# A change to a kernel

A Trainium2 kernel in raw Bass. Each change is traced through the code before it is run; then its result is given, and at the end why.

## The inputs

From the reference program:

~~~python
D_MODEL = 1024
BATCH = 1
SEQ = 1024
DEPTH = 2
DEC_BATCH = 8
DEC_SEQ = 4
PAST_LEN = 2048
PAGE_SIZE = 128
N_EVEN = (DEPTH + 1) // 2
N_ODD = DEPTH // 2
W_CONV = D_MODEL // 2
CONV_WIDTH = 31
N_HEADS = 8
HEAD_DIM = 64
KV_HEADS = 2
GROUP = N_HEADS // KV_HEADS
W_ATTN = N_HEADS * HEAD_DIM
KV_W = 2 * KV_HEADS * HEAD_DIM
CMP_STRIDE = 16
CMP_BLOCK = 2 * CMP_STRIDE
SEL_BLOCK = 64
N_SEL = 16
WINDOW = 512
Q_BLOCK = 128
W_POOL = D_MODEL
POOL_WINDOWS = (2, 4, 8, 16)
N_POOL_GROUPS = 4
POOL_GROUP_W = W_POOL // N_POOL_GROUPS
POOL_MAX = 16
LN_EPS = 1e-5
NEG_INF = -1e30
SEL_FORCE = 1e9
DEEPNORM_ALPHA = (2 * DEPTH) ** 0.25
DEEPNORM_BETA = (8 * DEPTH) ** -0.25
EVEN_SPLITS = (W_CONV, W_CONV, W_CONV, W_ATTN, KV_W, KV_W, KV_W, 3 * N_HEADS, W_ATTN)
E_IN = 3 * W_CONV + 2 * W_ATTN + 3 * KV_W + 3 * N_HEADS
kernel_name = 'hybrid_conv_nsa_pool_decoder_step'
~~~

The reference program's inputs, by name, type and shape:

~~~text
x_prompt: float32 [1, 1024, 1024]
x_sample: float32 [8, 4, 1024]
cache_kv_cmp: float32 [1, 160, 128, 2, 2, 64]
cache_kv_sel: float32 [1, 160, 128, 2, 2, 64]
state_win_kv: float32 [1, 8, 512, 2, 2, 64]
state_conv: float32 [1, 8, 30, 512]
state_pool: float32 [1, 8, 15, 1024]
page_table: int32 [8, 16]
w_in_even: float32 [1, 1024, 3352]
w_cmp: float32 [1, 32, 2, 2, 64]
conv_w: float32 [1, 31, 512]
conv_b: float32 [1, 512]
conv_ln_g: float32 [1, 512]
conv_ln_b: float32 [1, 512]
w_out_even: float32 [1, 1024, 1024]
w_in_odd: float32 [1, 1024, 2048]
w_pool_grp: float32 [1, 4, 256, 256]
pool_scale: float32 [1, 1024]
w_out_odd: float32 [1, 1024, 1024]
ln_g: float32 [2, 1024]
ln_b: float32 [2, 1024]
~~~

## The kernel

This version passes the check below. Parts that the changes do not touch are left out, as marked.

~~~python
from contextlib import ExitStack
import numpy as np
import concourse.bass as bass
from concourse import mybir
F32 = mybir.dt.float32
F32R = mybir.dt.float32r
BF16 = mybir.dt.bfloat16
I32 = mybir.dt.int32
ALU = mybir.AluOpType
ACT = mybir.ActivationFunctionType
AX = mybir.AxisListType.X
P = 128
D = 1024
# ... lines 14 to 18 left out
KT = D // P
# ... lines 20 to 22 left out
HD = 64
# ... lines 24 to 38 left out
SCALE = HD ** -0.5
# ... lines 40 to 51 left out
cp_after = {x: n + 1 for n, x in enumerate(CP_STEPS)}
# ... lines 53 to 56 left out
def ntok(tt):
    return min(P, T - tt * P)
def program(nc, x_prompt, x_sample, cache_kv_cmp, cache_kv_sel, state_win_kv, state_conv, state_pool, page_table,
            w_in_even, w_cmp, conv_w, conv_b, conv_ln_g, conv_ln_b, w_out_even, w_in_odd, w_pool_grp, pool_scale,
            w_out_odd, ln_g, ln_b, y_prompt, y_sample, o_kvc_p, o_kvs_p, o_win_p, o_conv_p, o_pool_p,
            o_kvc_s, o_kvs_s, o_win_s, o_conv_s, o_pool_s):
    ctx = ExitStack()
    with ctx:
# ... lines 65 to 67 left out
        def at(name, shape, dt, off):
            return nc.alloc_sbuf_tensor_at(name, shape, dt, offset=base + off)
        def sems(*names):
            return [ctx.enter_context(nc.semaphore(n)) for n in names]
        dram = lambda name, shape, dt=F32: nc.dram_tensor(name, shape, dt, kind="Internal").ap()
        gate_dram = dram("sample_gates", [DB, 8, DS, 3])
        x1_dram = dram("layer0_out", [T, D])
        PS = ctx.enter_context(nc.psum_tensor("PS", [P, 8, 512], F32))
# ... lines 76 to 82 left out
        AG = [at(f"AG{i}", [P, T], F32, o) for i, o in enumerate((126720, 132032, 193632, 197856))]
# ... lines 84 to 92 left out
        XIN = [at(f"XIN{i}", [P, D], F32, o) for i, o in enumerate(
# ... lines 94 to 162 left out
        def mm_cols(m):
# ... lines 164 to 168 left out
            if m < M_AG:
                g = m - M_Q
                return [(O_Q + g * HD, HD), (O_Q + (GROUP + g) * HD, HD)]
# ... lines 172 to 176 left out
            return [(O_BG + g * HD, HD), (O_BG + (GROUP + g) * HD, HD)]
# ... lines 178 to 186 left out
        def sp_program(sp):
            for tt in range(NTT):
                sp.dma_start(XIN[tt][0:ntok(tt), :], x_rows(tt)).then_inc(s_xin[tt], 16)
# ... lines 190 to 238 left out
        def low(eng, m):
            n = width(m)
            eng.wait_ge(s_wh, m + 1)
            eng.tensor_tensor(WL[:, m % 2, :, 0:n], WRAW[:, m % 2, :, 0:n], WH[:, m % 2, :, 0:n].bitcast(F32),
                              ALU.subtract).then_inc(s_wl, 1)
        def pool_program(po):
# ... lines 245 to 250 left out
            po.affine_select(out=ident[:, :], in_=ident[:, :], compare_op=ALU.not_equal, fill=1.0, base=0,
# ... lines 252 to 257 left out
            link(po.affine_select(out=mask_cmp[:, :], in_=mask_cmp[:, :], compare_op=ALU.is_ge, fill=NEG,
                                  base=CSTR * 56 - 2 * CSTR + 1, pattern=[[-CSTR, 120]], channel_multiplier=1))
            def gather(n):
# ... lines 261 to 270 left out
            gather(0)
# ... lines 272 to 278 left out
            for m in range(1, LOW_DVE[0]):
# ... lines 280 to 282 left out
                if m < 8:
                    gather(m)
# ... lines 285 to 293 left out
        def act_program(act):
            load_w(act, 0)
            act.dma_start(ROWS[0:CW, :], conv_w[0]).then_inc(s_rows, 16)
            for r, v in enumerate((conv_b, conv_ln_g, conv_ln_b)):
# ... lines 298 to 306 left out
            for tt in range(NTT):
                for hf in range(2):
                    act.wait_ge(s_xt, 2 * tt + hf + 1)
                    act.activation(XH[:, 4 * hf:4 * hf + 4, tok(tt)],
                                   PS[:, 3 + 2 * (tt % 2) + hf, :].rearrange("p (k t) -> p k t", k=4)[:, :, 0:ntok(tt)],
# ... lines 312 to 317 left out
            def evac(m):
                b0 = 3 * (m % 2)
                three = PS[:, b0:b0 + 3, 0:CH]
                act.wait_ge(s_mm, m + 1)
                if m < M_KV and m % 2 == 0:
                    i = m // 2
                    act.activation(U[:, i, CW - 1:CW - 1 + 2 * CH].rearrange("p (a c) -> p a c", a=2),
                                   PS[:, b0:b0 + 2, 0:CH], ACT.Copy)
                    act.activation(U[:, i, CW - 1 + 2 * CH:UW], PS[:, b0 + 2, 0:SEQ - 2 * CH], ACT.Copy)
                    act.activation(samples(U[:, i, UW:])[:, :, CW - 1:US],
                                   PS[:, b0 + 2, SEQ - 2 * CH:CH].rearrange("p (b t) -> p b t", b=DB),
# ... lines 329 to 349 left out
                elif m == M_G:
                    act.wait_ge(s_rowst, 32)
                    out, f = G[:, :], ACT.Sigmoid
                    three = PS[0:24, b0:b0 + 3, 0:CH]
# ... lines 354 to 426 left out
        def dve_program(v):
# ... lines 428 to 436 left out
            def low_x(tt):
                for hf in range(2):
                    v.wait_ge(s_xh, 2 * tt + hf + 1)
                    v.tensor_tensor(XL[:, 4 * hf:4 * hf + 4, tok(tt)],
                                    PS[:, 3 + 2 * (tt % 2) + hf, :].rearrange("p (k t) -> p k t", k=4)[:, :, 0:ntok(tt)],
                                    XHf[:, 4 * hf:4 * hf + 4, tok(tt)], ALU.subtract).then_inc(s_xl, 1)
# ... lines 443 to 550 left out
            for c in range(3):
                v.wait_ge(s_mean, c + 1)
                cols = slice(c * CH, c * CH + CH)
                for i in range(4):
                    ins = v.tensor_tensor(Y[:, i, cols], Y[:, i, cols], PS[:, LN_BANK[0][c], 0:CH], ALU.subtract)
# ... lines 556 to 566 left out
        def pe_program(pe):
# ... lines 568 to 575 left out
            def turn_x(tt):
                n = ntok(tt)
# ... lines 578 to 597 left out
            def block(m, kk, cs=range(3), halves=()):
                slot, mcols = m % 2, width(m)
                for n, (w, x) in enumerate(((WH, XH), (WH, XL), (WL, XH))):
                    for step, p, side in halves:
                        if step == 3 * kk + n:
                            compress(p, side)
                    for c in cs:
                        ins = pe.matmul(PS[0:mcols, 3 * slot + c, 0:CH], w[:, slot, kk, 0:mcols], x[:, kk, c * CH:(c + 1) * CH],
                                        start=(kk == 0 and n == 0), stop=(kk == KT - 1 and n == 2))
                return ins
            def first(c, kks):
# ... lines 609 to 611 left out
                for kk in kks:
                    ins = block(0, kk, (c,))
# ... lines 614 to 653 left out
            def one(m, between=()):
# ... lines 655 to 658 left out
                for kk in range(KT):
# ... lines 660 to 662 left out
                    ins = block(m, kk, halves=halves)
# ... lines 664 to 707 left out
            for tt in range(NTT):
                n = ntok(tt)
# ... lines 710 to 720 left out
            for n in range(5):
                if n == 4:
                    pe.wait_ge(s_stdc, 3)
                    for j, x in enumerate((3, 4, 5)):
# ... lines 725 to 739 left out
        PT = [at(f"PT{i}", [P, 512], F32, o) for i, o in enumerate((61952, 64000, 123520))]
# ... lines 741 to 744 left out
        UNITS = [(qt, gp, br) for qt in (3, 2, 1, 0, 4, 5, 6, 7) for gp in range(2) for br in (SELBR, WINB, CMPB)]
        NP = 2 * len(UNITS)
# ... lines 747 to 765 left out
        KTS = [at(f"KTS{i}", [P, 512], F32, o) for i, o in enumerate((114048, 116096, 101376, 103424))]
# ... lines 767 to 778 left out
        (s_qbd, s_gr, s_wc0, s_wc1, s_cnm, s_cex, s_pcn, s_rank, s_snm, s_eex, s_ern, s_esc, s_pvb,
         s_xf, s_xe) = sems(
            "s_qbd", "s_gr", "s_wc0", "s_wc1", "s_cnm", "s_cex", "s_pcn", "s_rank", "s_snm", "s_eex",
            "s_ern", "s_esc", "s_pvb", "s_xf", "s_xe")
        s_wc = [s_wc0, s_wc1]
        s_ring = sems("s_ring0", "s_ring1")
        (s_pvq,) = sems("s_pvq")
# ... lines 786 to 804 left out
        for j in range(2 * NP):
            n = banks_each(j // 4)
            nxt = (nxt + n - 1) // n * n % NB
            row_waits.append(max(holder.get(nxt + i, -1) for i in range(n)))
# ... lines 809 to 813 left out
        unit_last_turn = {u: t for t, (u, i) in enumerate(TURNS)}
        PV_PARTS = 6
        todo = {e: {} for e in ("PE", "DVE", "ACT", "POOL")}
        def step(engine, kind, what, ns, *after):
            todo[engine].setdefault(kind, []).append((what, ns, [x for x in after if x]))
        for p in range(NP):
            u, n = p // 2, nkeys(p // 2)
            step("PE", "S", ("S", p), 120 + 1.8 * n, *{("E", w // 2, w % 2) for w in row_waits[2 * p:2 * p + 2] if w >= 0})
            for h in range(2):
                step("DVE", "M", ("M", p, h), 110 + 1.06 * n, ("S", p))
                step("ACT", "E", ("E", p, h), 250 + 0.84 * n, ("M", p, h), ("T", unit_last_turn[u - 3]) if u >= 3 else None)
            step("DVE", "R", ("R", p), 170 if UNITS[u][2] != CMPB else 450, ("E", p, 1))
            step("POOL", "C", ("C", p), 660 + 1.7 * n, ("R", p))
        for t, (u, i) in enumerate(TURNS):
            step("PE", "T", ("T", t), 520, ("C", 2 * u), ("C", 2 * u + 1), ("P", t - 2) if t >= 2 else None)
            step("PE", "V", ("V", t), 550, ("P", t), ("O", u // 3 - 1) if u % 3 == 0 and i == 0 and u else None)
        for n in range(NO):
            step("DVE", "O", ("O", n), 420, ("V", unit_last_turn[3 * n + 2]))
        step("DVE", "Q", ("queries",), 1800)
        for i in range(4):
            step("POOL", "A", ("cast", i), 1030)
            step("DVE", "H", ("H", i), 1250, ("cast", i))
# ... lines 836 to 838 left out
        def fill(x, ns, *after):
            step("PE", "X", x, ns, bank7[0], *after)
            if x[0] != "pv" or x[2] == PV_PARTS - 1:
                BANK7.append(x)
        def take(engine, x, ns, *after):
            step(engine, "X", ("take", x), ns, x, *after)
            bank7[0] = ("take", x)
        fill(("csc",), 1200, ("queries",))
        step("DVE", "X", ("cmax",), 800, ("csc",))
        step("ACT", "X", ("cexp",), 750, ("cmax",))
        bank7[0] = ("cexp",)
        step("DVE", "X", ("cnorm",), 800, ("cexp",))
        fill(("gs",), 800, ("cnorm",))
        take("DVE", ("gs",), 1400)
        fill(("pct",), 400, ("take", ("gs",)))
        take("ACT", ("pct",), 450)
        step("POOL", "X", ("gather", 0, 0), 5000)
        step("POOL", "X", ("prep",), 3300)
        step("POOL", "X", ("gather", 0, 1), 5000, ("H", 3))
        step("DVE", "X", ("prep2",), 1000, ("prep",))
        for a in range(2):
            for n in range(6):
                step("DVE", "X", ("rank", a, n), 1050 if n < 5 else 450, ("prep",),
                     ("late", ("rank", a, n - 1) if n else ("rank", 0, 5), RANK_LAG) if a or n else None)
# ... lines 863 to 869 stand in the diff
                    key_tile(b, 4)
                fill(("scw", a, pair), 1000)
                take("DVE", ("scw", a, pair), 920)
            window_scores(0)
            for i in range(4):
                for b in four:
                    key_tile(b, i)
                if i < 2:
                    step("POOL", "X", ("gather", a, i + 2), 5000, ("kt", four[3], i))
                fill(("sc", a, i), 1100)
                take("DVE", ("sc", a, i), 770)
                if i == 2:
                    window_scores(1)
            fill(("new", a), 500)
            take("DVE", ("new", a), 550)
            step("DVE", "X", ("low", a), 330)
            for k in range(3):
                step("ACT", "X", ("sexp", a, k), 1100 if k < 2 else 920, ("low", a))
            step("DVE", "X", ("srec", a), 400, ("sexp", a, 2))
            for k in range(2):
                step("POOL", "X", ("sscale", a, k), 810 if k else 2080, ("srec", a))
            for i in range(6):
# ... lines 892 to 908 stand in the diff
        URGENT = {"PE": "SXTVY", "DVE": "PRMOQHXW", "ACT": "PXEW", "POOL": "CXAW"}
        HANDOVER = 130
        order = {e: [] for e in todo}
        now, end, copies, copier = dict.fromkeys(todo, 0), {}, {"DVE": [], "ACT": []}, []
        while any(todo[e][k] for e in todo for k in todo[e]) or copies["DVE"] or copies["ACT"]:
            first = None
            for e in todo:
                for rank, kind in enumerate(URGENT[e]):
                    if kind == "P":
                        if not copies[e]:
                            continue
                        t = copies[e][0]
                        what, ns, after = ("P", t), 690 if e == "DVE" else 600, [("T", t)] + ([("V", t - 3)] if t >= 3 else [])
                    elif todo[e].get(kind):
# ... lines 923 to 925 left out
                    if all((x[1] if x[0] == "late" else x) in end for x in after):
                        begin = max([now[e]] + [end[x[1]] + x[2] if x[0] == "late" else end[x] + HANDOVER for x in after])
                        if first is None or (begin, rank if e == first[2] else -1) < first[:2]:
# ... lines 929 to 933 left out
            if kind == "T":
                free = {c: max(now[c], end[what]) + ns * (1 + len(copies[c])) for c, ns in (("DVE", 690), ("ACT", 600))}
                copier.append(min(("ACT", "DVE"), key=free.get))
                copies[copier[-1]].append(what[1])
        filled = {x: n + 1 for n, x in enumerate(BANK7)}
# ... lines 939 to 942 left out
        def scores_of(p, h):
            u, b0 = p // 2, row_bank[2 * p + h]
            return flat(PS[:, b0:b0 + banks_each(u), :])[:, 0:nkeys(u)]
# ... lines 946 to 949 left out
        def rows_of(b):
            return slice(32 * (b % 4), 32 * (b % 4) + 32)
        def pair_rows(pair):
            return slice(64 * pair, 64 * pair + 64)
        def bank7_filled(x):
            return filled[x] - len([y for y in BANK7[:filled[x]] if y[0] == "pv"])
        def pe_attention(pe):
            def values(t, u, i):
# ... lines 958 to 962 left out
                kt = key_tiles(u)[i]
                for h in range(2):
                    hb = HD * h
                    v, rows = {SELBR: (TM[:, kt, 384 + hb:384 + hb + HD], P), WINB: (TM[:, kt, 640 + hb:640 + hb + HD], P),
                               CMPB: (VC[0:NCP, hb:hb + HD], NCP)}[br]
                    ins = pe.matmul(PS[hb:hb + HD, 6, 256 * gp:256 * gp + 256], v, PT[t % 3][0:rows, 256 * h:256 * h + 256],
# ... lines 969 to 973 left out
            def sample(x):
                if x[0] == "csc":
                    pe.wait_ge(s_qbd, 1)
                    pe.wait_ge(s_kcts, 1)
                    for b in range(DB):
                        ins = pe.matmul(PS[rows_of(b), 7, b // 4 * P:b // 4 * P + NCS], QBD[:, b, :], KCTS[:, b, 0:NCS],
# ... lines 980 to 994 left out
                elif x[0] == "kt":
                    _, b, i = x
                    bank7_free(x)
                    if i < 4:
                        pe.wait_ge(s_ring[i % 2], 64 * (3 * (b // 4) + i // 2 + 1))
# ... lines 1000 to 1005 left out
                elif x[0] in ("sc", "scw"):
                    bank7_free(x)
                    b0 = 4 * x[1] + (2 * x[2] if x[0] == "scw" else 0)
                    for b in range(b0, b0 + (2 if x[0] == "scw" else 4)):
                        ins = pe.matmul(PS[rows_of(b), 7, :], QBD[:, b, :], KTS[b % 4][:, :], start=True, stop=True)
                    ins.then_inc(s_xf, 1)
                elif x[0] == "new":
                    bank7_free(x)
                    for n, keys in enumerate((KV[:, 2, SEQ:T], KV[:, 4, SEQ:T])):
                        for b in range(4 * x[1], 4 * x[1] + 4):
                            ins = pe.matmul(PS[rows_of(b), 7, n * NSAMP:n * NSAMP + NSAMP], QBD[:, b, :], keys, start=True, stop=True)
                    ins.then_inc(s_xf, 1)
                elif x[0] == "pt":
                    _, a, i = x
                    bank7_free(x)
                    pe.wait_ge(s_esc, 2 * a + i // 4 + 1)
                    if i < 5:
                        for c in range(4):
                            p = SS[:, (4 * i + c) * P:(4 * i + c + 1) * P] if i < 4 else SW[:, c * P:c * P + P]
                            ins = pe.transpose(PS[:, 7, P * c:P * c + P], p, ident[:, :])
                    else:
                        pe.transpose(PS[0:NSAMP, 7, 0:P], SS[:, PAST:PAST + NSAMP], ident[:, :])
                        ins = pe.transpose(PS[0:NSAMP, 7, P:2 * P], SW[:, WIN:WIN + NSAMP], ident[:, :])
                    ins.then_inc(s_xf, 1)
                elif x[0] == "pv":
# ... lines 1031 to 1050 stand in the diff
                            v0 = n % 4 * 256 + P
                            w = RING[:, n // 4 % 2, b % 4, v0:v0 + P]
                        elif n < 20:
                            w = window(b)[:, n - 16, P:256]
                        if n < 20:
                            p = turned(n, 1)[:, 0, c0:c0 + 32]
                        elif n < 22:
                            v0 = 384 + 256 * (n - 20)
# ... lines 1059 to 1065 stand in the diff
                    pe.transpose(PS[:, 7, 0:P], OS[:, x[1], :], ident[:, :]).then_inc(s_xf, 1)
            pe.wait_ge(s_ev, 2 + NM + 1)
            values_from = next(p for p in range(NP) if max(row_bank[2 * p:2 * p + 2]) + banks_each(p // 2) > 3)
            for ev in order["PE"]:
                if ev == ("S", values_from):
                    values_copied(pe)
                if ev[0] == "S":
                    p = ev[1]
                    u = p // 2
                    qt, gp, br = UNITS[u]
                    g = 2 * gp + p % 2
                    k0, nk = P * key_tiles(u)[0], nkeys(u)
                    for b in range(0, nk, 512):
                        w = min(512, nk - b)
                        for h in range(2):
                            hb, j = HD * h, 2 * p + h
                            if b == 0 and row_waits[j] >= 0:
                                pe.wait_ge(s_exp, row_waits[j] + 1)
                            keys = {SELBR: KV[hb:hb + HD, 2, :], WINB: KV[hb:hb + HD, 4, :], CMPB: KCT[hb:hb + HD, 0, :]}[br]
                            ins = pe.matmul(PS[:, row_bank[j] + b // 512, 0:w], Q[hb:hb + HD, g, tok(qt)],
# ... lines 1086 to 1102 left out
                elif ev[0] == "Y":
                    pe.wait_ge(s_exp, 2 * NP)
                    pe_out_part(pe, 0, ev[1], range(FIRST_KK[0]))
# ... lines 1106 to 1114 left out
        def act_attention(act):
# ... lines 1116 to 1123 left out
            def sample(x):
# ... lines 1125 to 1135 left out
                elif x[0] == "take" and x[1][0] in ("pct", "kt", "pt"):
# ... lines 1137 to 1140 left out
                    elif x[0] == "kt":
# ... lines 1142 to 1151 left out
            for ev in order["ACT"]:
# ... lines 1153 to 1156 left out
                elif ev[0] == "woh":
                    if ev[1] == 0:
                        act.wait_ge(s_sc, 2 * NP)
# ... lines 1160 to 1162 left out
        def dve_attention(v, link):
# ... lines 1164 to 1173 left out
            def sample(x):
# ... lines 1175 to 1226 left out
                elif x[0] == "take":
                    x = x[1]
                    a = x[1]
                    if x[0] == "pv":
                        v.wait_ge(s_pvb, a + 1)
# ... lines 1232 to 1247 left out
                    else:
                        for h in range(2):
                            hb = HD * h
                            o = BG[hb:hb + HD, :, SEQ + 16 * a:SEQ + 16 * a + 16].rearrange("p g (b t) -> p b g t", t=DS)
                            src = PS[hb:hb + HD, 7, 0:P].rearrange("p (b h g t) -> p b h g t", b=4, h=2, g=GROUP)[:, :, h]
# ... lines 1253 to 1255 left out
            for ev in order["DVE"]:
# ... lines 1257 to 1270 left out
                elif ev[0] == "H":
                    i = ev[1]
                    v.wait_ge(s_ah, i + 1)
                    v.tensor_tensor(XL[:, i, :], Y[:, i, :], XHf[:, i, :], ALU.subtract).then_inc(s_al, 1)
                elif ev[0] == "queries":
                    dve_queries(v, link)
                elif ev[0] == "wol":
                    v.wait_ge(s_pvq, PV_PARTS)
# ... lines 1279 to 1285 left out
            v.sem_inc(s_done_attn, 1)
        (s_masks,) = sems("s_masks")
        def pool_masks(po, link):
            po.wait_ge(s_urow, 16 * (1 + DB))
            link(po.memset(MASKC[:, :], 0.0))
            link(po.affine_select(out=MASKC[:, SEQ - P:SEQ], in_=MASKC[:, SEQ - P:SEQ], compare_op=ALU.is_ge, fill=NEG, base=0,
                                  pattern=[[-1, P]], channel_multiplier=1))
            link(po.memset(MASKW[:, :], 0.0))
            link(po.affine_select(out=MASKW[:, 0:P], in_=MASKW[:, 0:P], compare_op=ALU.is_ge, fill=NEG, base=-1,
                                  pattern=[[1, P]], channel_multiplier=-1))
            link(po.affine_select(out=MASKW[:, WIN:WIN + P], in_=MASKW[:, WIN:WIN + P], compare_op=ALU.is_ge, fill=NEG, base=0,
# ... lines 1297 to 1300 left out
            for g in range(GROUP):
                link(po.affine_select(out=GSM[:, :].rearrange("p (a g t) -> p a g t", g=GROUP, t=DS),
                                      in_=GSM[:, :].rearrange("p (a g t) -> p a g t", g=GROUP, t=DS),
                                      compare_op=ALU.not_equal, fill=1.0, base=-DS * g,
                                      pattern=[[-16, 8], [0, GROUP], [-1, DS]], channel_multiplier=1))
            po.sem_inc(s_masks, 1)
        def pool_attention(po, link):
            def gather(a, q):
                for b in range(4 * a, 4 * a + 4):
                    o = 8 + 8 * q + b
                    po.indirect_dma_start(out=RING[:, q % 2, b % 4, :], out_offset=None, in_=sel_quarters,
                                          in_offset=bass.IndirectOffsetOnAxis(ap=idx[:, o:o + 1], axis=0))\
                        .then_inc(s_ring[q % 2], 16)
            scaled_pairs = 0
            for ev in order["POOL"]:
# ... lines 1316 to 1322 left out
                        c = (GROUP * h + 2 * gp + p % 2) * 3 + br
                        x = probs(u, 2 * (p % 2) + h, 0, nkeys(u))
                        po.tensor_scalar(x, x, RCP[:, stat(p, h):stat(p, h) + 1], GTOK[:, qt, c:c + 1], ALU.mult, ALU.mult)\
                            .then_inc(s_scl, 1)
                elif ev[0] == "sscale":
                    _, a, i = ev
                    x = (SS, SW)[i]
                    po.wait_ge(s_ern, a + 1)
                    po.wait_ge(s_scl, 2 * scaled_pairs)
                    po.tensor_scalar(x[:, :], x[:, :], ERC[:, 2 + i:3 + i], GR[:, a, 1 + i:2 + i], ALU.mult, ALU.mult)\
                        .then_inc(s_esc, 1)
                    po.wait_ge(s_esc, 2 * a + i + 1)
                elif ev[0] == "prep":
                    pool_prep(po, link)
# ... lines 1337 to 1347 stand in the diff
                elif ev[0] == "cast":
                    i = ev[1]
                    if i == 0:
                        po.wait_ge(s_tmt, 5)
                    po.tensor_copy(XH[:, i, :], Y[:, i, :]).then_inc(s_ah, 1)
                elif ev[0] == "wol":
                    po.wait_ge(s_pvq, PV_PARTS)
                    pool_out_weight(po, 0, ev[1])
        def sp_windows(sp, pair):
            for b in (2 * pair, 2 * pair + 1):
                sp.dma_start(window(b), state_win_kv[0, b].rearrange("(p k) x g d -> p k (x g d)", p=P)).then_inc(s_wc[b % 2], 16)
        def sp_windows_again(sp):
# ... lines 1360 to 1369 stand in the diff
            link(v.memset(QBD[:, :, :], 0.0))
            for h in range(2):
                hb = HD * h
                ins = v.tensor_copy(QBD[hb:hb + HD, :, 16 * h:16 * h + 16].rearrange("p b (g t) -> p b g t", g=GROUP),
                                    Q[hb:hb + HD, :, SEQ:T].rearrange("p g (b t) -> p b g t", t=DS))
            ins.then_inc(s_qbd, 1)
        def dve_prep(v, link):
            v.wait_ge(s_prep, 1)
            link(v.tensor_scalar(TI[:, 5:6], TI[:, 4:5], 3, None, ALU.bitwise_and))
            v.tensor_copy(TCOL, TI[:, 5:6])
            link(v.tensor_copy(C4, TI[:, 0:4]))
            v.tensor_scalar(WM4, C4, TCOL, NEG, ALU.is_le, ALU.mult)
            link(v.tensor_scalar(NM4, C4, TCOL, NEG, ALU.is_gt, ALU.mult))
            new = NEWM[:, :, :].rearrange("p a (b t) -> p (a b) t", t=DS)
            link(v.tensor_tensor(new, new, NM4.unsqueeze(1).to_broadcast([P, 2 * DB, DS]), ALU.add))
        (s_prep,) = sems("s_prep")
        def pool_prep(po, link):
# ... lines 1387 to 1391 left out
            link(po.affine_select(out=new, in_=new, compare_op=ALU.is_ge, fill=NEG, base=0,
                                  pattern=[[P, 2], [-32, DB], [0, DS]], channel_multiplier=1))
            po.affine_select(out=new, in_=new, compare_op=ALU.is_ge, fill=NEG, base=31,
                             pattern=[[-P, 2], [32, DB], [0, DS]], channel_multiplier=-1).then_inc(s_prep, 1)
            link(po.memset(LT[:, :, :], 1.0))
            po.affine_select(out=LT[:, :, :], in_=LT[:, :, :], compare_op=ALU.is_ge, fill=0.0, base=-1,
                             pattern=[[1, NFREE], [-1, NFREE]], channel_multiplier=0).then_inc(s_prep, 1)
        def act_join(act):
            act.wait_ge(s_done_attn, 1)
            for tt in range(NTT):
                act.activation(XH[:, 4:8, tok(tt)], BG[:, :, tok(tt)], ACT.Copy).then_inc(s_oh, 1)
            act.wait_ge(s_ol, NTT)
            act_out_weights(act, 0, range(4, KT))
        def dve_join(v):
            def low(tt):
                v.wait_ge(s_oh, tt + 1)
                v.tensor_tensor(XL[:, 4:8, tok(tt)], BG[:, :, tok(tt)], XHf[:, 4:8, tok(tt)], ALU.subtract).then_inc(s_ol, 1)
            for tt in range(NTT):
                low(tt)
            dve_out_weight(v, 5)
# ... lines 1412 to 1418 stand in the diff
        GB = at("GB", [P, 2, D], F32, 189408)
        BST = at("BST", [P, 2, 16], F32, 197600)
        names = ("wor0", "wor1", "wor2", "wor3", "woh", "wol", "wod", "gb", "xr0", "xr1", "y", "res", "var", "std", "aff", "xt",
                 "xh", "xl", "st0", "st1", "st2", "worb0", "worb1", "worb2", "worb3")
        OUT = dict(zip(names, sems(*[f"s_o_{n}" for n in names])))
        LEFT = dict(wor0=48, wor1=48, wor2=48, wor3=48, woh=KT, wol=KT // 2, gb=32, xr0=16 * 5, xr1=16 * 4, y=NTT, res=NTT, var=NTT, std=NTT,
                    aff=NTT, xt=0, xh=0, xl=0, st0=48, st1=48, st2=48)
        def wait_out(eng, layer, name, value):
            eng.wait_ge(OUT[name], value + (LEFT[name] if layer else 0))
        def wait_wol(eng, layer, kk):
            if layer:
                wait_out(eng, 1, "wol", kk + 1)
            else:
                eng.wait_ge(OUT[("wol", "wod")[kk % 2]], kk // 2 + 1)
        x1_rows = lambda tt: x1_dram[tok(tt), :]
        y_rows = lambda tt: y_prompt[0][tok(tt), :] if tt < NTT - 1 else y_sample.rearrange("b t d -> (b t) d")
        RES_IN = (x_rows, x1_rows)
        RES_OUT = (x1_rows, y_rows)
        W_OUT = (w_out_even[0], w_out_odd[0])
        def sp_out_loads(sp, layer):
            s = OUT
            def rows():
                for tt in range(2):
                    sp.dma_start(XR[layer][0:ntok(tt), tt, :], RES_IN[layer](tt)).then_inc(s[f"xr{tt}"], 16)
# ... lines 1443 to 1467 stand in the diff
                sp.dma_start(WORB[:, kk - 4, :], W_OUT[1][kk * P:kk * P + P, :]).then_inc(s[f"worb{kk - 4}"], 16)
            sp.wait_ge(s_gm, 8)
            rows()
        def sp_out_tiles(sp, layer):
            s = OUT
            for tt in range(NTT):
                n = ntok(tt)
                if tt + 2 < NTT:
                    wait_out(sp, layer, "res", tt + 1)
                    sp.dma_start(XR[layer][0:ntok(tt + 2), tt % 2, :], RES_IN[layer](tt + 2)).then_inc(s[f"xr{tt % 2}"], 16)
                wait_out(sp, layer, "aff", tt + 1)
                sp.dma_start(RES_OUT[layer](tt), R[layer][0:n, tt % 3, :]).then_inc(s[f"st{tt % 3}"], 16)
        def sp_out_end(sp, layer):
# ... lines 1481 to 1487 stand in the diff
                if layer and kk >= 4:
                    act.wait_ge(s[f"worb{kk - 4}"], 16)
                else:
                    wait_out(act, layer, f"wor{kk % 4}", 32 * (kk // 4) + 16)
# ... lines 1492 to 1498 stand in the diff
        def pool_out_weight(po, layer, kk):
            wait_out(po, layer, "woh", kk + 1)
# ... lines 1501 to 1509 stand in the diff
                    if layer:
                        pe.wait_ge(s_ml, kk + 1)
                if layer == 0 and kk == 4:
                    pe.wait_ge(s_ol, tt + 1)
                for i, (x, w) in enumerate(((XH, WOH), (XL, WOH), (XH, WOL))):
                    for hf in range(2):
                        ins = pe.matmul(PS[0:n, b0 + hf, :], x[:, kk, tok(tt)], w[:, kk, hf * 512:hf * 512 + 512],
                                        start=(kk == 0 and i == 0), stop=(kk == KT - 1 and i == 2))
            return ins
        def pe_out(pe, layer):
            s = OUT
            def turn(tt):
                n = ntok(tt)
                wait_out(pe, layer, "aff", tt + 1)
                if tt >= 2:
                    wait_out(pe, layer, "xl", 2 * (tt - 1))
                for hf in range(2):
                    for j in range(4):
                        ins = pe.transpose(PS[:, 4 + 2 * (tt % 2) + hf, j * P:j * P + n],
                                           R[layer][0:n, tt % 3, (4 * hf + j) * P:(4 * hf + j + 1) * P], ident[0:n, 0:n])
                    ins.then_inc(s["xt"], 1)
# ... lines 1531 to 1543 stand in the diff
            if layer == 0:
                pe.wait_ge(s_wl2, 1)
                wait_out(pe, 0, "res", NTT - 1)
                wait_out(pe, 0, "xl", 2 * 6)
                mixer_piece(pe, 0)
                turn(NTT - 2)
                wait_out(pe, 0, "res", NTT)
                mixer_piece(pe, 1)
                turn(NTT - 1)
        def dve_out(v, link, layer):
            s = OUT
            def low(tt):
                n = ntok(tt)
                for hf in range(2):
                    wait_out(v, layer, "xh", 2 * tt + hf + 1)
                    v.tensor_tensor(XL[:, 4 * hf:4 * hf + 4, tok(tt)],
# ... lines 1560 to 1566 stand in the diff
                wait_out(v, layer, "y", tt + 1)
                wait_out(v, layer, f"xr{tt % 2}", 16 * (tt // 2 + 1))
                if tt >= 3:
                    wait_out(v, layer, f"st{tt % 3}", 16 * (tt // 3))
                    if layer == 0:
                        wait_out(v, layer, "xt", 2 * (tt - 2))
                ins = v.scalar_tensor_tensor(r, XR[layer][0:n, tt % 2, :], ALPHA, flat(PS[0:n, b0:b0 + 2, :]), ALU.mult, ALU.add)
                ins.then_inc(s["res"], 1)
                wait_out(v, layer, "res", tt + 1)
                v.bn_stats(st[:, 0:6], r[:, 0:512])
                link(v.bn_stats(st[:, 6:12], r[:, 512:1024]))
                link(v.bn_aggr(st[:, 12:14], st[:, 0:12].rearrange("p (a c) -> p a c", a=2)))
                v.tensor_scalar(st[:, 14:15], st[:, 13:14], EPS, None, ALU.add).then_inc(s["var"], 1)
                if tt == 0:
                    wait_out(v, layer, "gb", 32)
                link(v.scalar_tensor_tensor(r, r, st[:, 12:13], GB[0:n, 0, :], ALU.subtract, ALU.mult))
                wait_out(v, layer, "std", tt + 1)
                link(v.reciprocal(st[:, 15:16], st[:, 14:15]))
                v.scalar_tensor_tensor(r, r, st[:, 15:16], GB[0:n, 1, :], ALU.mult, ALU.add).then_inc(s["aff"], 1)
# ... lines 1586 to 1590 left out
        def act_out(act, layer):
            s = OUT
            def high(tt):
                n = ntok(tt)
# ... lines 1595 to 1599 left out
            for tt in range(NTT):
                st = BST[0:ntok(tt), tt % 2, 14:15]
# ... lines 1602 to 1614 left out
        STP = at("STP", [120, D], F32, 197728)
        VROW = at("VROW", [NSAMP, 2, D], F32, 197728)
# ... lines 1617 to 1650 left out
        def mixer_piece(pe, c):
            for kk in range(KT):
                for n, (w, x) in enumerate(((WH, XH), (WH, XL), (WL, XH))):
# ... lines 1654 to 1656 left out
        def pe_mixer(pe):
# ... lines 1658 to 1666 left out
            def one(slot):
                b0 = 3 * slot
                for kk in range(KT):
                    for n, (w, x) in enumerate(((WH, XH), (WH, XL), (WL, XH))):
                        for c in range(3):
                            ins = pe.matmul(PS[:, b0 + c, 0:CH], w[:, slot, kk, :], x[:, kk, c * CH:(c + 1) * CH],
# ... lines 1673 to 1686 left out
            for part, (a, b) in enumerate(((0, 15), (15, 47))):
                if part:
# ... lines 1689 to 1695 left out
            for g in range(4):
                for e in range(2):
# ... lines 1698 to 1701 left out
                    for kk in range(2):
# ... lines 1703 to 1708 left out
                        for n, (w, x) in enumerate(((GH, hi), (GH, lo), (GL, hi))):
# ... lines 1710 to 1714 left out
        def act_mixer(act):
# ... lines 1716 to 1723 left out
            for m in range(NM2):
                b0 = 3 * (m % 2)
                act.wait_ge(s_mm2, m + 1)
                if m < KT:
# ... lines 1728 to 1732 left out
                    else:
                        act.activation(V[:, m, PMAX - 1:PMAX - 1 + 2 * CH].rearrange("p (a c) -> p a c", a=2),
                                       PS[:, b0:b0 + 2, 0:CH], ACT.Copy)
                        last = b0 + 2
# ... lines 1737 to 1740 left out
                else:
                    act.activation(GT[:, m - KT, :].rearrange("p (a c) -> p a c", a=3), PS[:, b0:b0 + 3, 0:CH],
# ... lines 1743 to 1766 left out
        def pool_mixer_weights(po):
            for m in range(2):
                po.wait_ge(s_wh2, m + 1)
                po.tensor_tensor(WL[:, m, :, :], WRAW[:, m, :, :], WH[:, m, :, :].bitcast(F32), ALU.subtract).then_inc(s_wl2, 1)
            for m in range(2, NM2):
                po.wait_ge(s_wh2, m + 1)
                po.tensor_tensor(WL[:, m % 2, :, :], WRAW[:, m % 2, :, :], WH[:, m % 2, :, :].bitcast(F32),
                                 ALU.subtract).then_inc(s_wl2, 1)
            po.wait_ge(s_gh, 1)
            po.tensor_tensor(GL[:, :, :], GRAW[:, :, :], GH[:, :, :].bitcast(F32), ALU.subtract).then_inc(s_gl, 1)
        def dve_mixer(v, link):
# ... lines 1778 to 1791 left out
            for ct in range(KT):
# ... lines 1793 to 1807 left out
                link(v.scalar_tensor_tensor(pr, cur_[:, PMAX - 1:VW], 1.0 / w, pr, ALU.mult, ALU.subtract))
                link(v.scalar_tensor_tensor(ps, samples(cur_[:, VW:])[:, :, PMAX - 1:VS], 1.0 / w, ps, ALU.mult,
                                            ALU.subtract))
# ... lines 1811 to 1815 left out
            for ct in range(2):
                v.wait_ge(s_d0h, ct + 1)
                v.tensor_tensor(D0L[:, ct, 0:SEQ], V[:, ct, PMAX - 1:VW], D0H[:, ct, 0:SEQ].bitcast(F32), ALU.subtract)
                v.tensor_tensor(D0L[:, ct, SEQ:T].rearrange("p (b t) -> p b t", b=DB),
                                samples(V[:, ct, VW:])[:, :, PMAX - 1:VS],
                                D0H[:, ct, SEQ:T].bitcast(F32).rearrange("p (b t) -> p b t", b=DB), ALU.subtract).then_inc(s_d0l, 1)
            v.wait_ge(s_mm2, NM2)
            v.sem_inc(s_d, KT)
            def low_pooled(ct):
                v.wait_ge(s_dh, ct - 1)
                v.tensor_tensor(XL[:, ct, 0:SEQ], V[:, ct, PMAX - 1:VW], XHf[:, ct, 0:SEQ], ALU.subtract)
                v.tensor_tensor(XL[:, ct, SEQ:T].rearrange("p (b t) -> p b t", b=DB),
                                samples(V[:, ct, VW:])[:, :, PMAX - 1:VS],
                                XHf[:, ct, SEQ:T].rearrange("p (b t) -> p b t", b=DB), ALU.subtract).then_inc(s_dl, 1)
# ... lines 1830 to 1834 left out
            def low_gated(ct):
                v.wait_ge(s_mh, ct + 1)
                v.tensor_tensor(XL[:, ct, :], GT[:, ct, :], XHf[:, ct, :], ALU.subtract).then_inc(s_ml, 1)
# ... lines 1838 to 1865 left out
        (s_done_attn,) = sems("s_done_attn")
# ... lines 1867 to 1887 left out
        block = ctx.enter_context(nc.Block())
        @block.sync
        def _(sp):
            sp_program(sp)
        @block.gpsimd
        def _(po):
            pool_program(po)
        @block.scalar
        def _(act):
            act_program(act)
        @block.vector
        def _(v):
            dve_program(v)
        @block.tensor
        def _(pe):
            pe_program(pe)
_INS = ['x_prompt', 'x_sample', 'cache_kv_cmp', 'cache_kv_sel', 'state_win_kv', 'state_conv', 'state_pool', 'page_table',
        'w_in_even', 'w_cmp', 'conv_w', 'conv_b', 'conv_ln_g', 'conv_ln_b', 'w_out_even', 'w_in_odd', 'w_pool_grp',
        'pool_scale', 'w_out_odd', 'ln_g', 'ln_b']
_OUTS = [(1, SEQ, D), (DB, DS, D),
         (1, 1, SEQ, 2, 2, HD), (1, 1, SEQ, 2, 2, HD), (1, 1, WIN, 2, 2, HD), (1, 1, CW - 1, WC), (1, 1, PMAX - 1, D),
         (1, DB, DS, 2, 2, HD), (1, DB, DS, 2, 2, HD), (1, DB, WIN, 2, 2, HD), (1, DB, CW - 1, WC), (1, DB, PMAX - 1, D)]
def kernel(**inputs):
# ... lines 1911 to 1918 left out
    for i, shape in enumerate(_OUTS):
# ... lines 1920 to 1923 left out
~~~

## The check

Each version is built for the chip and then run in the instruction-level simulator with its race detector on. The run must end, and the outputs must be finite and agree with the reference within bounds. A version can fail by a data race, a semaphore race, a deadlock, NaN or inf, wrong values, a read of memory that it has not written, or a refusal by the build. The simulator fills memory that was never written with NaN and refuses most reads of bytes that still belong to an earlier tile.

## Change 1, to the kernel above

~~~diff
--- before.py
+++ after.py
@@ -863,7 +863,8 @@
         for a in range(2):
             four = range(4 * a, 4 * a + 4)
             def key_tile(b, i):
-                fill(("kt", b, i), 520, ("late", ("gather", a, i), 6000) if i < 4 else None)
+                fill(("kt", b, i), 520, ("late", ("gather", a, i), 7500) if i < 4 else ("late", ("kt", four[1], 4), 6000) if b in four[2:]
+                     else ("late", ("pv", 0, 3), 6000) if a else None)
                 take("ACT", ("kt", b, i), 600, ("rank", 1, 5))
             def window_scores(pair):
                 for b in four[2 * pair:2 * pair + 2]:
@@ -892,17 +893,18 @@
                 fill(("pt", a, i), 550 if i < 5 else 250, ("sscale", a, i // 4))
                 take("ACT", ("pt", a, i), 600)
             for k in range(PV_PARTS):
-                fill(("pv", a, k), (1150, 950, 1400, 950, 950, 950)[k], ("late", ("gather", a, k + 1), 6000) if k in (3, 4) else None)
+                fill(("pv", a, k), (2000, 1080, 1080, 600, 1080, 1080)[k],
+                     ("late", ("gather", a, k), 7500) if k > 3 else ("late", ("pv", a, 0), 6000) if k == 3 else None)
                 bank7[0] = None
-                if k < 2:
-                    step("POOL", "X", ("gather", a, 4 + k), 5000, ("pv", a, k))
-                if k in (3, 4) and a == 0:
-                    step("POOL", "X", ("gather", 1, k - 3), 5000, ("pv", a, k))
+                if k in (1, 2):
+                    step("POOL", "X", ("gather", a, 3 + k), 5000, ("pv", a, k))
+                if k in (4, 5) and a == 0:
+                    step("POOL", "X", ("gather", 1, k - 4), 5000, ("pv", a, k))
             take("DVE", ("pv", a, PV_PARTS - 1), 250)
             fill(("ot", a), 200)
             take("DVE", ("ot", a), 450)
         for kk in range(4):
-            step("ACT", "W", ("woh", kk), 1060, ("S", NP - 1), ("late", ("pv", 1, 3 + kk // 2), 6000))
+            step("ACT", "W", ("woh", kk), 1060, ("S", NP - 1), ("late", ("pv", 1, 4 if kk > 1 else 0), 6000))
             step("DVE" if kk % 2 else "POOL", "W", ("wol", kk), 1100 if kk % 2 else 2700, ("woh", kk))
         for tt in range(2):
             step("PE", "Y", ("Y", tt), 5200, ("wol", 3), ("wol", 2), ("E", NP - 1, 1))
@@ -1031,20 +1033,20 @@
                     _, a, part = x
                     if part == 0:
                         bank7_free(("pv", a, PV_PARTS - 1))
-                    if part in (3, 4):
-                        pe.wait_ge(s_ring[part - 3], 64 * (3 * a + 3))
-                    if part == 5:
+                    if part > 3:
+                        pe.wait_ge(s_ring[part - 4], 64 * (3 * a + 3))
+                    if part == 3:
                         for i in range(2):
                             pe.wait_ge(s_wc[i], 16 * (3 * a + 3))
                     four = range(4 * a, 4 * a + 4)
-                    quarter = {0: 2, 1: 3, 3: 0, 4: 1}.get(part)
-                    terms = [(22, b) for b in four] if part == 0 else []
-                    if quarter is not None:
-                        terms += [(n, b) for n in range(4 * quarter, 4 * quarter + 4) for b in four]
-                    elif part == 2:
-                        terms += [(n, b) for n in range(16, 20) for b in four[2:]] + [(n, b) for n in (20, 21) for b in four]
+                    if part == 0:
+                        terms = [(22, b) for b in four] + [(n, b) for n in range(16, 20) for b in four[2:]]
+                        terms += [(n, b) for n in (20, 21) for b in four]
+                    elif part == 3:
+                        terms = [(n, b) for n in range(16, 20) for b in four[:2]]
                     else:
-                        terms += [(n, b) for n in range(16, 20) for b in four[:2]]
+                        quarter = {1: 2, 2: 3, 4: 0, 5: 1}[part]
+                        terms = [(n, b) for n in range(4 * quarter, 4 * quarter + 4) for b in four]
                     for n, b in terms:
                         c0 = 32 * (b % 4)
                         if n < 16:
@@ -1059,7 +1061,7 @@
                             p, w = PTN[:, n - 20, c0:c0 + 32], TM[0:NSAMP, 8, v0:v0 + P]
                         else:
                             p, w = PTC[0:NCS, b // 4, rows_of(b)], VCN[0:NCS, b, :]
-                        ins = pe.matmul(PS[rows_of(b), 7, 0:P], p, w, start=(n == 22), stop=(n == (19 if b in four[:2] else 7)))
+                        ins = pe.matmul(PS[rows_of(b), 7, 0:P], p, w, start=(n == 22), stop=(n == 7))
                     ins.then_inc(s_pvb if part == PV_PARTS - 1 else s_pvq, 1)
                 elif x[0] == "ot":
                     bank7_free(x)
@@ -1337,11 +1339,11 @@
                 elif ev[0] == "gather":
                     _, a, q = ev
                     if q >= 4:
-                        po.wait_ge(s_pvq, 5 * a + q - 3)
+                        po.wait_ge(s_pvq, 5 * a + q - 2)
                     elif q >= 2:
                         po.wait_ge(s_xf, bank7_filled(("kt", 4 * a + 3, q - 2)))
                     elif a:
-                        po.wait_ge(s_pvq, 4 + q)
+                        po.wait_ge(*((s_pvb, 1) if q else (s_pvq, 5)))
                     elif q:
                         po.wait_ge(s_al, 4)
                     gather(a, q % 4)
@@ -1360,10 +1362,10 @@
             for a in range(2):
                 sp.wait_ge(s_xf, bank7_filled(("kt", 4 * a + 1, 4)))
                 sp_windows(sp, 2 * a + 1)
-                sp.wait_ge(s_pvq, 5 * a + 3)
+                sp.wait_ge(s_pvq, 5 * a + 1)
                 sp_windows(sp, 2 * a)
                 if a == 0:
-                    sp.wait_ge(s_pvb, 1)
+                    sp.wait_ge(s_pvq, 4)
                     sp_windows(sp, 2)
         def dve_queries(v, link):
             v.wait_ge(s_tmt, 5)
@@ -1412,7 +1414,8 @@
             dve_out_weight(v, 7)
         WOH = at("WOH", [P, KT, D], F32R, 67584)
         WOL = at("WOL", [P, KT, D], F32R, 101376)
-        WOR = [at("WOR0", [P, 4, D], F32, 134144), at("WOR1", [P, 4, D], F32, 164832)]
+        WOR0 = [at(f"WOR0_{i}", [P, D], F32, o) for i, o in enumerate((192480, 196576, 134144, 138240, 142336, 146432))]
+        WOR1 = at("WOR1", [P, 4, D], F32, 164832)
         WORB = at("WORB", [P, 4, D], F32, 139520)
         XR = [at("XR0", [P, 2, D], F32, 150528), at("XR1", [P, 2, D], F32, 155904)]
         R = [at("R0", [P, 3, D], F32, 134144), at("R1", [P, 3, D], F32, 139520)]
@@ -1443,25 +1446,35 @@
                 for r, t in enumerate((ln_g, ln_b)):
                     sp.dma_start(GB[:, r, :], t[layer].partition_broadcast(P)).then_inc(s["gb"], 16)
             if layer == 0:
-                for kk in range(4):
-                    if kk % 2 == 0:
-                        sp.wait_ge(s_pvq, 9 + kk // 2)
-                    sp.dma_start(WOR[0][:, kk, :], W_OUT[0][kk * P:kk * P + P, :]).then_inc(s[f"wor{kk}"], 16)
+                def block(kk):
+                    sp.dma_start(raw_out(0, kk), W_OUT[0][kk * P:kk * P + P, :]).then_inc(s[f"wor{kk}"], 16)
+                sp.wait_ge(s_pvq, 6)
+                block(0)
+                block(1)
+                sp.wait_ge(s_pvq, 10)
+                block(2)
+                block(3)
+                sp.wait_ge(s_pvb, 2)
                 for tt in range(2):
                     sp.dma_start(XR[0][0:ntok(tt), tt, :], RES_IN[0](tt)).then_inc(s[f"xr{tt}"], 16)
-                sp.wait_ge(s_done_attn, 1)
-                for r, t in enumerate((ln_g, ln_b)):
-                    sp.dma_start(GB[:, r, :], t[0].partition_broadcast(P)).then_inc(s["gb"], 16)
                 for kk in range(4, KT):
-                    wait_wol(sp, 0, kk - 4)
+                    if kk >= 6:
+                        wait_wol(sp, 0, kk - 4)
+                    else:
+                        wait_out(sp, 0, "woh", kk - 3)
                     for h in range(2):
                         r0 = WC + (GROUP * h + kk - 4) * HD
-                        sp.dma_start(WOR[0][HD * h:HD * h + HD, kk % 4, :], W_OUT[0][r0:r0 + HD, :])\
-                            .then_inc(s[f"wor{kk % 4}"], 16)
+                        sp.dma_start(raw_out(0, kk)[HD * h:HD * h + HD, :], W_OUT[0][r0:r0 + HD, :]).then_inc(s[f"wor{kk % 4}"], 16)
+                    if kk == 5:
+                        sp.wait_ge(s_done_attn, 1)
+                        for i in range(2):
+                            wait_wol(sp, 0, i)
+                        for r, t in enumerate((ln_g, ln_b)):
+                            sp.dma_start(GB[:, r, :], t[0].partition_broadcast(P)).then_inc(s["gb"], 16)
                 return
             sp.wait_ge(s_mm2, NM2)
             for kk in range(4):
-                sp.dma_start(WOR[1][:, kk, :], W_OUT[1][kk * P:kk * P + P, :]).then_inc(s[f"wor{kk}"], 16)
+                sp.dma_start(WOR1[:, kk, :], W_OUT[1][kk * P:kk * P + P, :]).then_inc(s[f"wor{kk}"], 16)
             sp.wait_ge(s_vst, 16 * (1 + DB))
             sp.wait_ge(s_gm, 2)
             for kk in range(4, KT):
@@ -1481,7 +1494,9 @@
             for i in range(3):
                 wait_out(sp, layer, f"st{i}", 16 * (NTT // 3))
         def raw_out(layer, kk):
-            return WORB[:, kk - 4, :] if layer and kk >= 4 else WOR[layer][:, kk % 4, :]
+            if layer:
+                return WORB[:, kk - 4, :] if kk >= 4 else WOR1[:, kk, :]
+            return WOR0[kk if kk < 6 else kk - 4][:, :]
         def act_out_weights(act, layer, kks=range(KT)):
             s = OUT
             for kk in kks:
@@ -1492,7 +1507,7 @@
                 act.activation(WOH[:, kk, :], raw_out(layer, kk), ACT.Copy).then_inc(s["woh"], 1)
         def dve_out_weight(v, kk):
             wait_out(v, 0, "woh", kk + 1)
-            v.tensor_tensor(WOL[:, kk, :], WOR[0][:, kk % 4, :], WOH[:, kk, :].bitcast(F32), ALU.subtract).then_inc(OUT["wod"], 1)
+            v.tensor_tensor(WOL[:, kk, :], raw_out(0, kk), WOH[:, kk, :].bitcast(F32), ALU.subtract).then_inc(OUT["wod"], 1)
         def pool_out_weights(po, layer):
             for kk in (range(KT) if layer else range(4, KT, 2)):
                 pool_out_weight(po, layer, kk)
@@ -1501,9 +1516,12 @@
             if layer and kk:
                 po.wait_ge(s_ml, kk)
             po.tensor_tensor(WOL[:, kk, :], raw_out(layer, kk), WOH[:, kk, :].bitcast(F32), ALU.subtract).then_inc(OUT["wol"], 1)
-        FIRST_KK = (4, 6)
+        FIRST_KK = (4, 4)
+        OUT_BANKS = ((0, 2), (6, 0, 2, 4))
+        def out_bank(layer, tt):
+            return OUT_BANKS[layer][tt % len(OUT_BANKS[layer])]
         def pe_out_part(pe, layer, tt, kks):
-            n, b0 = ntok(tt), 2 * (tt % 2)
+            n, b0 = ntok(tt), out_bank(layer, tt)
             for kk in kks:
                 if tt == 0:
                     wait_wol(pe, layer, kk)
@@ -1531,13 +1549,14 @@
             def part(tt, kks):
                 return pe_out_part(pe, layer, tt, kks)
             for tt in range(NTT):
-                if tt >= 2:
-                    wait_out(pe, layer, "res", tt - 1)
+                in_turn = len(OUT_BANKS[layer])
+                if tt >= in_turn:
+                    wait_out(pe, layer, "res", tt - in_turn + 1)
                 if tt == 0 and layer:
+                    part(0, range(FIRST_KK[1]))
                     pe.wait_ge(s_ge, KT - 1)
-                    part(0, range(FIRST_KK[1]))
+                    part(1, range(FIRST_KK[1]))
                     pe.wait_ge(s_ge, KT)
-                    part(1, range(FIRST_KK[1]))
                 part(tt, range(FIRST_KK[layer] if tt < 2 else 0, KT)).then_inc(s["y"], 1)
                 if layer == 0 and tt >= 2:
                     turn(tt - 2)
@@ -1560,7 +1579,7 @@
                                     PS[:, 4 + 2 * (tt % 2) + hf, :].rearrange("p (k t) -> p k t", k=4)[:, :, 0:n],
                                     XHf[:, 4 * hf:4 * hf + 4, tok(tt)], ALU.subtract).then_inc(s["xl"], 1)
             for tt in range(NTT):
-                n, b0 = ntok(tt), 2 * (tt % 2)
+                n, b0 = ntok(tt), out_bank(layer, tt)
                 r, st = R[layer][0:n, tt % 3, :], BST[0:n, tt % 2, :]
                 if layer == 0 and tt >= 3:
                     low(tt - 3)
~~~

### Trace

1. The diff, in order.
   - Scheduler, `key_tile`: new "late" edges and a lag of 7500.
   - Scheduler, `pv` loop: new costs, new parts for gathers 4 and 5 and for gathers (1,0) and (1,1). `woh` now hangs on `("pv",1,0)` or `("pv",1,4)`.
   - PE `pv` body: parts reordered over RING, windows, PTN, VCN into bank 7, with `stop=(n == 7)`.
   - Pool gather waits on `s_pvq`, `s_pvb`.
   - SP window waits.
   - WOR split into `WOR0` (six 4096-byte tiles) and `WOR1`.
   - `sp_out_loads` for layer 0 rewritten; `raw_out` and `dve_out_weight` adapted.
   - `FIRST_KK` is (4, 4); `OUT_BANKS` gives layer 1 bank pairs 6, 0, 2, 4; PE waits and DVE's `b0` follow.

2. Does every term still come once and in a legal order? Part 0: n=22, then 16–19 for `four[2:]`, then 20 and 21. Part 1: quarter 2 (n 8–11). Part 2: quarter 3 (12–15). Part 3: 16–19 for `four[:2]`. Part 4: 0–3. Part 5: 4–7. All 23 terms occur for each b. Each b starts with n=22 in its own 32-row quadrant; the Trainium skill's PSUM page says a first matmul clears the written bits of bank × quadrant, so the four groups in bank 7 stay apart. The last term of each b is n=7, which `stop` names.

3. RING slots. Slot is `n // 4 % 2`: quarter 2 in slot 0, quarter 3 in slot 1. Quarter 2 is in place at part 1, because `kt` with i=2 waited `64 * (3a + 2)` on `s_ring[0]`; i=3 did it for slot 1. Gather q=4 overwrites slot 0 after `s_pvq >= 5a + 2`, which is parts 0 and 1 done; q=5 after `5a + 3`, which is part 2. Part 4 waits `s_ring[0] >= 64*(3a+3)`, part 5 the same on slot 1. Each slot gets three gathers of 64 per a, so 192 and 384 are the full counts. Gather (1,0) waits `s_pvq >= 5`: parts 0–4 of a=0 signal it, so slot 0's last reader is finished. Gather (1,1) waits `s_pvb >= 1`, part 5. No increment of a slot's next gather can stand in for an earlier one.

4. Windows. SP reloads pair 2a+1 after `kt(4a+1,4)`. Part 0 reads that pair and needs it landed; the scores of `four[2:]` used it earlier on PE, though the `s_wc` wait for i=4 is left out. Then SP waits `s_pvq >= 5a+1` (1, then 6) and reloads pair 2a; part 3 waits `16*(3a+3)` = 48, 96. For a=0 pair 2 comes after `s_pvq >= 4`, which is part 3. Counts per semaphore are 16, 32, 48, 64, 80, 96. Consistent.

5. Could the new waits form a cycle? PE part 3 needs the windows that SP issues after part 0; part 4 needs gather 4, after part 1; part 5 needs gather 5, after part 2. For a=1, `kt(4,4)` needs pair 2, released by `pv(0,3)`. The scheduler has edges for these, and Pool's X list is built in the same order. Only the last part enters BANK7, and `bank7_filled` still subtracts it, so the `s_xf` counts keep their meaning. No cycle.

6. WOR0 addresses. Tiles 2–5 lie at 134144, 138240, 142336, 146432 and end at 150528, the old WOR0 range. Tiles 0 and 1 are at 192480–196576 and 196576–200672. Blocks 2 and 3 wait `s_pvq >= 10`, the end of `pv(1,4)`; XR0 at 150528 now waits `s_pvb >= 2`. That matches a RING whose slot 0 covers 134144 and whose slot 1 reaches XR0, though its allocation is left out: the old waits released 134144 after slot 0's last part and XR0 after slot 1's.

7. Do tiles 0 and 1 overwrite something live at `s_pvq >= 6`? By then PE has finished every transpose of SS and SW, all `pt` copies, PTN, PTC and VCN reads. Windows, RING and the turned probabilities stay live. The buffer at 192480 is left out, so this cannot be closed from print. The same limit holds for WOL[0:2] and WOH[0:2], now written as early as `s_pvq >= 6`; the explicit `po.wait_ge(s_pvq, PV_PARTS)` is that same 6.

8. Later overlaps of the tiles. GB is 189408–197600 and crosses both; SP waits `s_done_attn`, then wol >= 1 and wod >= 1, which are the last readers of blocks 0 and 1. BST at 197600 lies in tile 1; DVE read tile 1 itself in `wol` 1 after ACT's `woh` reached 2, and it writes BST only after `y`, before which PE waited for that read's `wod`. R0 covers tiles 2, 3 and 4; DVE writes it after `y`, and PE's first tile waits for every `wol` or `wod`, so each raw block has been read.

9. Reuse and counts. Block 4 goes to a fresh tile and waits woh >= 1, block 5 woh >= 2: ACT has met wor0 at 16 before its next 32 arrive, so that 16 is unambiguous. Block 6 goes to tile 2 after `wait_wol(2)`, that is wol >= 2; block 7 to tile 3 after wod >= 2. `raw_out(0, 6)` gives index 2. ACT waits 48 for kk 4–7, and `LEFT` of 48 stays right. SP blocks on `s_done_attn` only after blocks 0–5 are queued; DVE's `wol` 1 and 3 need only blocks 0–3. No deadlock.

10. Layer 1 banks. tt = 0, 1, 2, 3, 4 use pairs 6, 0, 2, 4, 6. At tt=4 the wait is res >= 1, at tt=5 res >= 2, at tt=8 res >= 5 for pair 6, last used by tt=4. DVE reads by the same `out_bank`. Pair 0 is entered after `s_ge >= 7`, as before; pairs 2 and 4 follow `s_ge >= 8`.

11. Are banks 6 and 7 free before any `s_ge` wait? Mixer `one` uses 3*slot to +2, so 0–5. The turn of tt=7 used 6 and 7, and its xh and xl readers precede `pe_mixer`'s use of XL. The `(0,15),(15,47)` pieces of `pe_mixer` may well use 6 and 7; their lines and their evacuation are left out. Before the first matmul, however, `pe.wait_ge(s_ml, kk + 1)` holds PE until DVE's `low_gated(0)`, which itself waits on `s_mh`. Evacuations earlier in either engine's stream would thereby be ordered; which engine does them is unseen. The old step from 7 to 8 for banks 2 and 3 agrees with groups alternating 0–2 and 3–5.

12. `FIRST_KK[1]` of 4: part(0, 0..3), part(1, 0..3), then each continues 4..7. Starts are at kk=0 in different banks, and no other start falls in them meanwhile. `s_ml` for kk 4–7 is met in the later tt=0 part. All group matmuls are already issued, so PE withholds nothing from ACT.

13. Weighing: every printed count, slot and bank closes. The riskiest new access is the load of blocks 0 and 1 at 192480 after `sp.wait_ge(s_pvq, 6)`; that line covers everything part 0 and the turns read, but the owner of those bytes is unseen. Next is bank pair 6 in layer 1, held by the `s_ml` wait. Should either fail, it would be a data race. The forecast is a pass.

Verdict before the run: it passes the check (chance of passing: 75 in 100).

### Result

The version passed the check. It also gave the right result on a Trainium2 chip.

## Why change 1 passed

A near version failed with a semaphore race:

~~~text
SemaphoreRace: Activation (I-2396) waits for semaphore $200 s_o_wor0 >= 16, which can be met by SP (I-289) (incremented it to 16) and also by SP (I-298) (incremented it to 48): on hardware the wait may pass after either.
~~~

From that version to this one:

~~~diff
--- before.py
+++ after.py
@@ -1461,4 +1461,6 @@
                     if kk >= 6:
                         wait_wol(sp, 0, kk - 4)
+                    else:
+                        wait_out(sp, 0, "woh", kk - 3)
                     for h in range(2):
                         r0 = WC + (GROUP * h + kk - 4) * HD
~~~

Six raw tiles now serve layer 0. Blocks 4 and 5 go to `WOR0` tiles that no earlier block used, so memory no longer makes SP wait for an earlier block's readers, but the semaphores are still shared. Block 0 and block 4 both raise `wor0`: block 0 to 16, then block 4's two 64-row loads to 32 and 48. ACT takes block 0 on `wor0` >= 16 and block 4 on 48.

The line that keeps this right is `wait_out(sp, 0, "woh", kk - 3)`. For kk=4 it asks for `woh` >= 1. ACT raises `woh` with the activation that follows its wait for 16, so block 4 is issued only after that wait has passed. For kk=5 the value is 2, guarding `wor1` likewise.

The near version lacks just the `else` branch holding that line. Its message names ACT's wait for `s_o_wor0` >= 16, met by SP I-289 (to 16) and by SP I-298 (to 48). The message shows the fault: a wait must not be satisfiable by an increment that it does not count and that is ordered neither after the wait nor after the increments that it counts. The Trainium skill's DMA page gives the hardware ground: early engine completions of a later DMA on the same semaphore can fill the count before the first has landed. Blocks 6 and 7 are held by `wait_wol(sp, 0, kk - 4)`.

The trace in hindsight. The forecast was right. Step 9 decided it: it quotes block 4 waiting for `woh` >= 1 and block 5 for 2, and says ACT has met 16 before the next 32 arrive. Recounted: 16 + 32 = 48, as `32 * (kk // 4) + 16` gives for kk 4 to 7. Step 7 left the owner of 192480 open, step 11 the last users of banks 6 and 7; both rest on left-out lines, and step 12's claim that all group matmuls are already issued does too. The simulator's pass shows no race there in the run; the chip run shows right values only. The step 13 ranking put the load at 192480 first, while the near version's run shows the shared `wor0` count was the fragile point.

To carry over. When DMA loads get fresh buffers but keep a semaphore used by earlier loads, check that the later load is still issued only after the consumer's wait for the earlier count has passed, or after the earlier loads' increments; a free buffer does not order the count.
